# A change to a kernel

A Trainium2 kernel in raw Bass. Each change is traced through the code before it is run; then its result is given, and at the end why.

## The inputs

From the reference program:

~~~python
D_MODEL = 1024
BATCH = 1
SEQ = 256
DEPTH = 1
CHUNK = 64
MEM_LEN = 256
FOX_HEADS = 8
FOX_HEAD_DIM = 64
FOX_WIDTH = FOX_HEADS * FOX_HEAD_DIM
POOL_WIDTH = D_MODEL - FOX_WIDTH
POOL_WINDOWS = (2, 4, 8, 16)
POOL_GROUPS = len(POOL_WINDOWS)
POOL_GROUP_DIM = POOL_WIDTH // POOL_GROUPS
IN_COLS = 3 * FOX_WIDTH + POOL_WIDTH + FOX_HEADS
MEM_HEADS = 4
MEM_HEAD_DIM = 128
MEM_WIDTH = MEM_HEADS * MEM_HEAD_DIM
D_FF = ((-(-8 * D_MODEL // 3) + 255) // 256) * 256
Q_BLOCK = 128
EPS = 1e-6
DEPTH_2 = 2
N_A_LAYERS = DEPTH_2 // 2
N_B_LAYERS = DEPTH_2 - N_A_LAYERS
HEAD_DIM = 64
N_HEADS = D_MODEL // (2 * HEAD_DIM)
D_FF_2 = 2816
CONV_WIDTH = 3
NORM_EPS = 1e-6
_drawn_inputs = setup_inputs
def setup_inputs(seed=0):
    out = dict(first_inputs(seed))
    for name, value in second_inputs(seed + 1).items():
        if name != "x":
            out[name + "_2"] = value
    return out
def setup_inputs(seed=0):
    import zlib
    import numpy as np
    out = dict(_drawn_inputs(seed))
    spreads = {}
    factors = {'g_q_fox': 3.135,
     'g_k_fox': 3.151,
     'g_mem_q': 6.713,
     'g_mem_kv': 4.337,
     'g_q_mem': 6.553,
     'g_k_mem': 6.325,
     'g_ffn': 5.26,
     'kv_norm_g_2': 28.392,
     'attn_subln_g_2': 39.512,
     'norm_g_2': 6.601,
     'attn_lambda_2': 8.0}
    for name, (base, spread) in spreads.items():
        noise = np.random.default_rng([zlib.crc32(name.encode()), seed]).standard_normal(out[name].shape)
        drawn = base * np.exp(spread * noise) if base else spread * noise
        out[name] = __import__('jax').numpy.asarray(drawn.astype(out[name].dtype))
    for name, factor in factors.items():
        out[name] = (out[name] * factor).astype(out[name].dtype)
    return out
~~~

## The kernel

This version passes the check below. Parts that the changes do not touch are left out, as marked.

~~~python
import math
from contextlib import ExitStack
import numpy as np
import concourse.bass as bass
from concourse import mybir
F32 = mybir.dt.float32
F32R = mybir.dt.float32r
ALU = mybir.AluOpType
ACT = mybir.ActivationFunctionType
AX = mybir.AxisListType
P = 128
S = 256
TOKS = S // P
D = 1024
KD = D // P
HALF = 512
FOX_H, FOX_DH = 8, 64
MEM_H, MEM_DH = 4, 128
DIFF_H, DIFF_DH = 8, 64
FF = 2816
FJ = FF // 256
# ... lines 22 to 24 left out
RING = 3
UNIT = 2048
U_IN, U_MEMKV, U_OUT, U_MQ, U_MO = 0, 8, 12, 16, 18
U_FFN = (20, 53, 102, 135, 184)
U_CIN, U_COUT = 86, 98
U_K, U_Q0, U_V0, U_Q1, U_V1, U_O = 168, 172, 174, 176, 178, 180
UNITS = 217
# ... lines 32 to 42 left out
        _t += TOKS * _c // 2
CHUNKS = dict(XT_ORDER)
# ... lines 45 to 50 stand in the diff
G_N2, G_CONV, G_ROWS1 = 0, 96, 120
G_MIX, G_MEMKV, G_MEMQ, G_FFN, G_KV, G_POOL, G_SUB, G_QF, G_KF, G_QM, G_KM = (
# ... lines 53 to 55 left out
def n2(layer, i):
    return G_N2 + (layer * 6 + i) * KD
def build(nc, a, out):
# ... lines 59 to 62 left out
    with ctx:
        def sb(name, shape, dt=F32):
            return ctx.enter_context(nc.sbuf_tensor(name, shape, dt))
        def sem(name):
            return ctx.enter_context(nc.semaphore(name))
# ... lines 68 to 75 stand in the diff
        QT = sb("QT", [P, 8, S])
        KT = sb("KT", [P, 8, S])
        VD = sb("VD", [P, TOKS, D])
        memKT = VD[:, 0, :].rearrange("p (c t) -> p c t", c=MEM_H)
        memV = VD[:, 1, :].rearrange("p (t c) -> p t c", t=TOKS)
        yhi = sb("mem_T_hi", [P, KD, S], F32R)
# ... lines 82 to 89 stand in the diff
        gpost = sb("gpost", [P, D])
        gains = sb("gains", [P, 176])
        grow1 = sb("grow1", [P, P])
        grow2 = sb("grow2", [P, P])
        ident = sb("ident", [P, P])
# ... lines 95 to 99 left out
        SQ = tmp[:, :, :].rearrange("p t c -> p (t c)")
# ... lines 101 to 105 left out
        wf = sb("wf", [P, KD, FOX_H])
        wfhi = sb("wf_hi", [P, KD, FOX_H], F32R)
        wflo = sb("wf_lo", [P, KD, FOX_H], F32R)
        bf = sb("b_forget", [P, FOX_H])
        lamp = sb("lamp", [P, 4, DIFF_DH])
        lam4 = sb("lam4", [P, 4])
# ... lines 112 to 117 stand in the diff
        mhalf = sb("minus_half", [P, 16])
        fl = sb("forget", [P, 4, 16])
# ... lines 120 to 127 left out
        scores = [work[:, 384 * i:384 * i + 384] for i in range(4)]
        probs = [work[:, 1536 + 384 * i:1920 + 384 * i] for i in range(4)]
# ... lines 130 to 135 stand in the diff
                Z[:, :, 0:D].rearrange("p m (c t) -> p m c t", c=4)]
        mprobs = [work[:, 512 * i:512 * i + 512] for i in range(4)]
# ... lines 138 to 150 left out
        B = [ctx.enter_context(nc.psum_tensor(f"B{i}", [P, HALF], F32)) for i in range(6)]
        T = [ctx.enter_context(nc.psum_tensor(f"T{i}", [P, HALF], F32)) for i in range(2)]
        PAIR = [(B[0], B[1]), (B[2], B[3]), (B[4], B[5])]
        TURN = [T[0], T[1], B[4], B[5]]
        TURN_LATE = [T[0], T[1], B[2], B[3]]
# ... lines 156 to 161 stand in the diff
        w_loaded = [sem(f"w_loaded{s}") for s in range(RING)]
        w_hi, w_lo, w_used = sem("w_hi_written"), sem("w_lo_written"), sem("w_unit_used")
# ... lines 164 to 173 left out
        t_done, xt_hi, xt_lo = sem("chunk_turned"), sem("xt_hi_written"), sem("xt_lo_written")
        ssq, rstd = sem("row_squares_summed"), sem("row_rstd_ready")
        h_up = sem("h_part_updated")
# ... lines 177 to 196 left out
        kv_t, kv_hi, kv_lo = sem("kv_chunks_turned"), sem("kv_T_hi_written"), sem("kv_T_lo_written")
        q_t, q_hi, q_lo = sem("q_chunks_turned"), sem("q_T_hi_written"), sem("q_T_lo_written")
# ... lines 199 to 204 stand in the diff
                                                  sem("conv_taps_summed"), sem("conv_x_ready"))
        dve_step, pool_step = sem("dve_step"), sem("pool_step")
# ... lines 207 to 214 left out
        SLOTS = ((2, 3), (3, 2), (3, 3), (3, 2), (3, 2), (3, 3), (3, 2), (3, 2))
# ... lines 216 to 218 left out
        def _(sp):
# ... lines 220 to 228 left out
            def ffn(u0, w_gu, w_dn):
                gu = w_gu.rearrange("(k p) f -> p k f", p=P)
                def up(j, u, slot, k0):
                    r = raw[slot][:, :].rearrange("p (k c) -> p k c", k=4)
                    load(u, slot, [(r[:, :, 0:256], gu[:, k0:k0 + 4, bass.ds(j * 256, 256)]),
                                   (r[:, :, 256:512], gu[:, k0:k0 + 4, bass.ds(j * 256 + FF, 256)])])
                def down(j, u, slot):
                    rows = w_dn[bass.ds(j * 256, 256), :].rearrange("(k p) f -> p k f", p=P)
                    load(u, slot, [(raw[slot][:, D * k:D * k + D], rows[:, k, :]) for k in range(2)])
                up(0, u0, u0 % RING, 0)
                up(0, u0 + 1, (u0 + 1) % RING, 4)
                def step(i):
                    up(i + 1, u0 + 2 + 3 * i, (u0 + 2) % RING, 0)
                    up(i + 1, u0 + 3 + 3 * i, (u0 + 3) % RING, 4)
                    down(i, u0 + 4 + 3 * i, (u0 + 4) % RING)
                with sp.Fori(0, FJ - 2) as i:
                    step(i)
                step(FJ - 2)
                down(FJ - 1, u0 + 32, (u0 + 32) % RING)
# ... lines 248 to 279 left out
        def _(pool):
            steps = [0]
            def link(ins):
                steps[0] += 1
                ins.then_inc(pool_step, 1)
                pool.wait_ge(pool_step, steps[0])
# ... lines 286 to 315 left out
            def windows():
                pool.wait_ge(pt_out, 2)
                pool.wait_ge(pads_ok, 3)
                for g, w in enumerate(WINDOWS[:3]):
                    src = poolT[g]
                    for level in range(g + 1):
# ... lines 322 to 325 left out
                        src = dst
# ... lines 327 to 331 left out
            def rsqrt(dst, var, src, scale, eps, done):
                link(pool.tensor_scalar(var, src, scale, eps, ALU.mult, ALU.add))
                pool.tensor_tensor(dst, var, mhalf[:, 0:dst.shape[1]], ALU.pow).then_inc(done, 1)
            def row_stat(name):
                s = ST[name]
                for t in range(TOKS):
                    pool.wait_ge(ssq, 4 * s + 2 * t + 2)
# ... lines 339 to 344 stand in the diff
            row_stat("h0")
# ... lines 346 to 356 left out
            for t in range(TOKS):
                c = slice(t * MEM_H, t * MEM_H + MEM_H)
                pool.wait_ge(hn_sum, 3 + t + 1)
                link(pool.tensor_scalar(HV[:, 3, c], HS[:, 3, c], 1.0 / MEM_DH, EPS, ALU.mult, ALU.add))
                link(pool.tensor_tensor(HV[:, 3, c], HV[:, 3, c], mhalf[:, 0:MEM_H], ALU.pow))
                pool.tensor_tensor(HR[:, 3, c], HV[:, 3, c], RS[:, ST["h1"], t:t + 1].to_broadcast([P, MEM_H]),
                                   ALU.mult).then_inc(hn_r, 1)
# ... lines 364 to 369 stand in the diff
            for n, g in enumerate((2, 4)):
                pool.wait_ge(ev_a, EV_CIN + g + 1)
                pool.wait_ge(ev_d, EV_CIN + g + 1)
                pool.tensor_tensor(conv_places[g - 1], conv_places[g - 1], conv_places[g], ALU.mult).then_inc(conv_p, 1)
# ... lines 374 to 379 stand in the diff
            pool.wait_ge(w_used, U_COUT + 4)
            pool.wait_ge(alibi_ok, 1)
            pool.memset(qz_g[0][DIFF_DH:P, 0], 0.0).then_inc(qz_ok, 1)
            pool.wait_ge(qz_ok, 3)
# ... lines 384 to 389 stand in the diff
                    .then_inc(alibi_ok, 1)
            row_stat("y3")
# ... lines 392 to 394 left out
            pool.wait_ge(rstd, 2 * ST["h7"] + 2)
# ... lines 396 to 399 left out
            for p in range(4):
# ... lines 401 to 404 left out
                link(pool.tensor_tensor(e, l0, l0, ALU.mult))
                pool.tensor_scalar(epsl[:, c], epsl[:, c], SUB_M * EPS, 0.0, ALU.mult, ALU.add).then_inc(eps_l, 1)
                pool.wait_ge(hn_sum, HN_D + p + 1)
                pool.tensor_tensor(HR[:, 4, c], HV[:, 4, c], mhalf[:, 0:4], ALU.pow).then_inc(hn_r, 1)
# ... lines 409 to 414 stand in the diff
            act.dma_start(ident[:, :], a["c_ident"]).then_inc(in_id, 16)
# ... lines 416 to 418 left out
            def split(u, slot, n):
                act.wait_ge(w_loaded[slot], 32 * (n + 1))
                if not (isinstance(u, int) and u < RING):
                    act.wait_ge(w_used, u - RING + 1)
                act.activation(whi[slot][:, :], raw[slot][:, :], ACT.Copy).then_inc(w_hi, 1)
            def split_at(*units):
                for u in units:
                    if u < UNITS:
                        split(u, u % RING, u // RING)
            def turned_hi(name, gain_cols, t, k0=0, k1=KD):
                for k in range(k0, min(k1, CHUNKS[name])):
                    if k % 2 == 0:
                        act.wait_ge(t_done, TD[name] + (t * CHUNKS[name] + k) // 2 + 1)
                    g = gain_cols(k)
# ... lines 433 to 444 stand in the diff
                tok_squares(stat, lambda t, half: h[:, t, half * HALF:half * HALF + HALF], t, waits)
            def sum_squares(stat, reader, u_last, late_split=None, gain=0, pairs=PAIR):
                tok_squares(stat, lambda t, half: pairs[half][t][:, :], 0,
                            [(tok0_done, 2 * H_UP[reader] + half + 1) for half in range(2)])
                if late_split is not None:
# ... lines 450 to 458 left out
            def evac(e, u_last, dst, pair, stat):
                act.wait_ge(w_used, u_last + 1)
                act.wait_ge(rstd, 2 * ST[stat] + 1)
                act.activation(dst, pair[0][:, :], ACT.Copy, scale=RS[:, ST[stat], 0:1]).then_inc(ev_a, 1)
# ... lines 463 to 473 left out
            def mem_round_hi(r):
                t, k0 = r // 2, 4 * (r % 2)
                act.wait_ge(mem_t, r + 1)
                for j in range(4):
                    g = G_MEMKV + k0 + j
                    act.activation(yhi[:, k0 + j, t * P:t * P + P], T[1][:, j * P:j * P + P], ACT.Copy,
                                   scale=gains[:, g:g + 1]).then_inc(mem_hi, 1)
# ... lines 481 to 486 left out
            def fox_queries_out():
                act.wait_ge(ht, 2 * HT_QF + 1)
                act.wait_ge(qz_ok, 2)
                for m in range(2):
                    r = slice(m * FOX_DH, m * FOX_DH + FOX_DH)
                    ins = act.activation(qz_g[0][r, m, 0:2, :], T[0][r, :].rearrange("p (c t) -> p c t", c=2), ACT.Copy,
                                         scale=gains[r, G_QF:G_QF + 1])
# ... lines 494 to 548 left out
            for i in range(FOX_H):
# ... lines 550 to 573 left out
                elif i == 6:
# ... lines 575 to 577 left out
                    for g in range(4):
                        act.activation(xhi[:, 4 + g, :], B[g // 2][:, g % 2 * S:g % 2 * S + S], ACT.Copy,
                                       scale=gains[:, G_POOL + g:G_POOL + g + 1]).then_inc(pool_hi, 1)
# ... lines 581 to 591 left out
            def mem_queries_out():
                act.wait_ge(ht, 2 * HT_QM + 1)
                act.activation(QT[:, 0:4, 0:P], T[0][:, :].rearrange("p (c t) -> p c t", c=4), ACT.Copy,
                               scale=gains[:, G_QM:G_QM + 1]).then_inc(ht_a, 1)
            for t in range(TOKS):
                act.wait_ge(*((w_used, U_MQ + 2) if t else (mq_tok0, 1)))
                act.wait_ge(rstd, 2 * ST["h1"] + t + 1)
                act.wait_ge(hn_sum, 3)
                act.activation(SQ[:, t * HALF:t * HALF + HALF], PAIR[0][t][:, :], ACT.Square,
                               scale=RS[:, ST["h1"], t:t + 1]).then_inc(hn_sq, 1)
# ... lines 602 to 604 left out
            for i in range(MEM_H + 1):
                if i < MEM_H:
                    act.wait_ge(at_x, M_X + i + 1)
                    for t in range(TOKS):
                        col = 2 * i + t
                        act.activation(mprobs[i][:, t * S:t * S + S], B[i][:, t * S:t * S + S], ACT.Exp,
# ... lines 611 to 613 left out
                if i == 2:
# ... lines 615 to 667 stand in the diff
            turned("cin", lambda k: n2(0, 2) + k, U_CIN, lambda t: h_squares("h4", "cin", t))
            def conv_evac(g):
                evac(EV_CIN + g, U_CIN + 2 * g + 1, conv_places[g][:, 0, :], PAIR[g % 3], "h4")
            def conv_u_out(p):
# ... lines 672 to 678 left out
                for k in (2 * p, 2 * p + 1):
                    ins = act.activation(convx[:, k, :], u[:, k % 2, :], ACT.Copy,
                                         scale=gains[:, G_CONV + 16 + k:G_CONV + 17 + k])
# ... lines 682 to 711 left out
            def q_round_hi(j):
                act.wait_ge(q_t, j + 1)
                for c in range(2):
                    g = n2(1, 2) + 2 * j + c
                    ins = act.activation(xhi[:, 2 * j + c, :], T[j % 2][:, c * S:c * S + S], ACT.Copy,
                                         scale=gains[:, g:g + 1])
# ... lines 718 to 805 left out
        def _(dve):
            steps = [0]
            def link(ins):
                steps[0] += 1
                ins.then_inc(dve_step, 1)
                dve.wait_ge(dve_step, steps[0])
            def split(u, slot):
                dve.wait_ge(w_hi, u + 1)
                dve.tensor_tensor(wlo[slot][:, :], raw[slot][:, :], whi[slot][:, :].bitcast(F32), ALU.subtract)\
                    .then_inc(w_lo, 1)
            def split_at(*units):
                for u in units:
                    if u < UNITS:
                        split(u, u % RING)
# ... lines 820 to 839 left out
            def evac(e, u_last, dst, pair, stat):
                dve.wait_ge(w_used, u_last + 1)
                dve.wait_ge(rstd, 2 * ST[stat] + 2)
                dve.tensor_scalar(dst, pair[1][:, :], RS[:, ST[stat], 1:2], None, ALU.mult).then_inc(ev_d, 1)
# ... lines 844 to 847 left out
            def head_scale(n, x, heads, dh):
                dve.wait_ge(hn_r, n + 1)
                v = x.rearrange("p t (h d) -> p t h d", d=dh)
                for t in range(TOKS):
                    r = HR[:, n, t * heads:(t + 1) * heads].unsqueeze(2).to_broadcast([P, heads, dh])
                    dve.tensor_tensor(v[:, t], v[:, t], r, ALU.mult).then_inc(hn_x, 1)
            def heads_out(n, dst, gain_col=None, scale=1.0, bank=T[1]):
                dve.wait_ge(ht, 2 * n + 2)
# ... lines 856 to 866 stand in the diff
                else:
                    dve.wait_ge(h_up, h_ready(reader, 0, 1))
# ... lines 869 to 875 stand in the diff
                    c = slice(half * HALF, half * HALF + HALF)
                    dve.scalar_tensor_tensor(out=h[:, t, c], in0=tmp[:, half, :], scalar=RS[:, ST[stat], t:t + 1],
                                             in1=h[:, t, c], op0=ALU.mult, op1=ALU.add).then_inc(h_up, 1)
# ... lines 879 to 898 left out
            def widest_window():
                src = poolT[3]
                for level in range(4):
# ... lines 902 to 904 left out
                    src = dst
# ... lines 906 to 915 left out
            def fox_max(i):
# ... lines 917 to 919 left out
                for t, c0, c1 in ((0, 0, 128), (1, 128, 384)):
                    dve.scalar_tensor_tensor(out=scores[i % 4][:, c0:c1], in0=B[i % 2][:, c0:c1],
                                             scalar=cn[:, t, i:i + 1], in1=foxmask[:, c0:c1], op0=ALU.add,
                                             op1=ALU.add).then_inc(at_m, 1)
# ... lines 924 to 926 left out
            turned("x", lambda k: G_MIX + k, U_IN, late_split="between")
# ... lines 928 to 933 stand in the diff
            dve.wait_ge(gain_ok, 6)
            dve.wait_ge(wf_hi_s, 1)
            dve.tensor_tensor(wflo[:, :, :], wf[:, :, :], wfhi[:, :, :].bitcast(F32), ALU.subtract).then_inc(wf_lo_s, 1)
# ... lines 937 to 939 left out
            for i in range(2):
                link(dve.tensor_tensor(work[:, 64 * i:64 * i + DIFF_DH], lamp[:, 2 * i, :], lamp[:, 2 * i + 1, :], ALU.mult))
                dve.reduce_sum(lam4[:, i:i + 1], work[:, 64 * i:64 * i + DIFF_DH], AX.X).then_inc(lam_ok, 1)
# ... lines 943 to 946 left out
            for t in range(TOKS):
                dve.scalar_tensor_tensor(out=f2[:, t, :], in0=T[1][:, 8 * t:8 * t + 8], scalar=RS[:, ST["h0"], t:t + 1],
                                         in1=bf[:, :], op0=ALU.mult, op1=ALU.add).then_inc(f_out, 1)
# ... lines 950 to 1049 left out
            for t in range(TOKS):
                c = slice(t * MEM_H, t * MEM_H + MEM_H)
                dve.wait_ge(hn_sq, 3 + t + 1)
                dve.tensor_reduce(HS[:, 3, c], SQ[:, t * HALF:t * HALF + HALF].rearrange("p (h d) -> p h d", d=MEM_DH),
                                  AX.X, ALU.add).then_inc(hn_sum, 1)
                dve.wait_ge(hn_r, 3 + t + 1)
                dve.tensor_tensor(Z[:, t, 0:HALF].rearrange("p (h d) -> p h d", d=MEM_DH),
                                  PAIR[0][t][:, :].rearrange("p (h d) -> p h d", d=MEM_DH),
                                  HR[:, 3, c].unsqueeze(2).to_broadcast([P, MEM_H, MEM_DH]), ALU.mult).then_inc(hn_x, 1)
            dve.wait_ge(ht, 2 * HT_QM + 2)
            dve.tensor_scalar(QT[:, 0:4, P:2 * P], T[1][:, :].rearrange("p (c t) -> p c t", c=4), gains[:, G_QM:G_QM + 1],
                              None, ALU.mult).then_inc(ht_d, 1)
            for i in range(MEM_H):
# ... lines 1063 to 1065 left out
                dve.tensor_reduce(nmax[:, 2 * i:2 * i + 2], B[i][:, :].rearrange("p (t c) -> p t c", t=2), AX.X,
                                  ALU.max, negate=True).then_inc(at_x, 1)
# ... lines 1068 to 1079 stand in the diff
            def ffn(f, stat, reader, gain, update=lambda t: None, late_split=None, kv=False):
# ... lines 1081 to 1123 stand in the diff
            def conv_taps(p):
                dve.wait_ge(conv_u, p + 1)
# ... lines 1126 to 1295 left out
        def _(pe):
# ... lines 1297 to 1304 left out
            def product(bank, s, c, k, t, first, last, hi=xhi, lo=xlo):
                x = slice(t * P, t * P + P)
                pe.matmul(bank[:, :], lo[:, k, x], whi[s][:, c], start=first, stop=False)
                pe.matmul(bank[:, :], hi[:, k, x], wlo[s][:, c], start=False, stop=False)
                return pe.matmul(bank[:, :], hi[:, k, x], whi[s][:, c], start=False, stop=last)
            def columns(k):
                return slice(k % 4 * HALF, k % 4 * HALF + HALF)
# ... lines 1312 to 1589 left out
            for t in range(TOKS):
                for half in range(2):
                    for k in range(4):
                        if t == 0:
                            pe.wait_ge(w_lo, U_MO + half + 1)
# ... lines 1595 to 1673 stand in the diff
                down(last % RING, 1, 0, last=True)
                down(last % RING, 1, 1, last=True).then_inc(w_used, 1)
            ffn(0, "ffn0", h_waits("ffn0"))
            ffn(1, "ffn1", h_waits("ffn1"))
            first_group(U_CIN, "cin", PAIR[0], h, h_waits("cin"))
            def conv_feed(p, is_b):
                if not is_b:
                    pe.wait_ge(conv_p, p // 2 + 1)
                    src = Z[:, :, 512:1024] if p < 2 else Z[:, :, 1536:2048]
                    if p >= 2:
                        pe.wait_ge(conv_x, p - 1)
                else:
                    evacuated(EV_CIN + (0 if p < 2 else 5))
                    src = Z[:, :, 0:512] if p < 2 else nat[:, :, 512:1024]
# ... lines 1688 to 1898 left out
    ones = np.float32(1.0)
# ... lines 1900 to 1928 left out
~~~

## The check

Each version is built for the chip and then run in the instruction-level simulator with its race detector on. The run must end, and the outputs must be finite and agree with the reference within bounds. A version can fail by a data race, a semaphore race, a deadlock, NaN or inf, wrong values, a read of memory that it has not written, or a refusal by the build. The simulator fills memory that was never written with NaN and refuses most reads of bytes that still belong to an earlier tile.

## Change 1, to the kernel above

~~~diff
--- before.py
+++ after.py
@@ -45,6 +45,8 @@
 ST = {n: i for i, n in enumerate(["h0", "mem", "h1", "h2", "h3", "y0", "h4", "y1", "h5", "y2", "h6", "y3",
                                   "h7", "y4", "h8", "y5"])}
 MEAN = {n: 4.0 if n in ("y0", "y2", "y3", "y5") else 1.0 for n in ST}
+FFN_STAT = ("h2", "h3", "h5", "h6", "h8")
+FFN_OF = {"y0": 1, "y2": 2, "y3": 3, "y5": 4}
 H_UP = {n: i for i, n in enumerate(["mq", "ffn0", "ffn1", "cin", "ffn2", "ffn3", "q", "ffn4", "out"])}
 def h_ready(reader, t, half):
     return 4 * H_UP[reader] + 2 * t + half + 1
@@ -68,8 +70,8 @@
         raw = [sb(f"w_raw{s}", [P, UNIT]) for s in range(RING)]
         whi = [sb(f"w_hi{s}", [P, UNIT], F32R) for s in range(RING)]
         wlo = [sb(f"w_lo{s}", [P, UNIT], F32R) for s in range(RING)]
-        xhi = sb("xt_hi", [P, KD, S], F32R)
-        xlo = sb("xt_lo", [P, KD, S], F32R)
+        xx = sb("xt", [P, KD, 2, S], F32R)
+        xlo, xhi = xx[:, :, 0, :], xx[:, :, 1, :]
         h = sb("h", [P, TOKS, D])
         nat = sb("nat", [P, TOKS, D])
         Z = sb("Z", [P, TOKS, 4 * HALF])
@@ -82,8 +84,8 @@
         ylo = sb("mem_T_lo", [P, KD, S], F32R)
         ahi = sb("act_hi", [P, 2 * S], F32R)
         alo = sb("act_lo", [P, 2 * S], F32R)
-        last_hi = xhi[:, KD - 2:KD, :].rearrange("p k t -> p (k t)")
-        last_lo = xlo[:, KD - 2:KD, :].rearrange("p k t -> p (k t)")
+        act_hi2, act_lo2 = [v[:, :].rearrange("p (k t) -> p k t", k=2) for v in (ahi, alo)]
+        last_hi, last_lo = xhi[:, KD - 2:KD, :], xlo[:, KD - 2:KD, :]
         work = sb("work", [P, 4096])
         junk = sb("junk", [P, HALF])
         tmp = sb("tmp", [P, TOKS, HALF])
@@ -112,6 +114,7 @@
         SS = sb("row_squares", [P, len(ST), TOKS, 2])
         SV = sb("row_var", [P, len(ST), TOKS])
         RS = sb("row_rstd", [P, len(ST), TOKS])
+        RQ = sb("row_rstd_for_squares", [P, len(FFN_STAT), TOKS])
         HS = sb("head_squares", [P, 5, 16])
         HV = sb("head_var", [P, 5, 16])
         HR = sb("head_rstd", [P, 5, 16])
@@ -130,6 +133,10 @@
         pT = [work[:, 3072 + 512 * i:3584 + 512 * i] for i in range(2)]
         gate = work[:, 0:512].rearrange("p (t c) -> p t c", t=2)
         actn = work[:, 512:1024].rearrange("p (t c) -> p t c", t=2)
+        gate_s, gate_f, act_f = work[:, 2304:2816], work[:, 2816:3328], work[:, 3328:3840]
+        up_s = work[:, 0:512]
+        rb, rdiag = SQ[:, 0:S], SQ[:, S:2 * S]
+        ones = grow1
         uT = work[:, 1024:1024 + 4 * (S + 2)].rearrange("p (k t) -> p k t", k=4)
         convx = QT
         qz_g = [QT[:, :, :].rearrange("p (c m) t -> p m c t", m=2),
@@ -156,6 +163,8 @@
         def turn_banks(name):
             return TURN_LATE if name == "ffn4" else TURN
         GU = PAIR[2]
+        CB = [B[4], B[5], T[0], T[1]]
+        AT, RB = B[2], B[3]
         FILL = PAIR[1]
         OUTP = (PAIR[1], PAIR[0])
         AO = (PAIR[0], PAIR[2])
@@ -199,6 +208,10 @@
         ao_t, ao_hi, ao_lo = sem("head_pair_turned"), sem("head_pair_T_hi_written"), sem("head_pair_T_lo_written")
         qz_ok = sem("query_halves_zeroed")
         lam_ok = sem("lambda_ready")
+        ones_ok, rd_ok, rb_done, rb_ok = sem("ones_ready"), sem("rstd_diag_ready"), sem("rstd_row_done"), sem("rstd_row_out")
+        rq_ok = sem("rstd_for_squares_ready")
+        gsum_ok = sem("gate_T_summed")
+        gs_ok, us_ok, si_ok, fa_ok = (sem("gate_T_scaled"), sem("up_T_summed"), sem("gate_T_silu"), sem("act_T_ready"))
         gate_ok, act_ok, act_t, act_hi, act_lo = (sem("gate_ready"), sem("act_ready"), sem("act_turned"),
                                                   sem("act_hi_written"), sem("act_lo_written"))
         conv_p, conv_t, conv_u, conv_c, conv_x = (sem("conv_product_ready"), sem("conv_turned"), sem("conv_u_out"),
@@ -339,6 +352,10 @@
                     v = SV[:, s, t:t + 1]
                     link(pool.tensor_scalar(v, SS[:, s, t, 0:1], SS[:, s, t, 1:2], MEAN[name] * EPS, ALU.add, ALU.add))
                     pool.tensor_tensor(RS[:, s, t:t + 1], v, mhalf[:, 0:1], ALU.pow).then_inc(rstd, 1)
+            def rstd_for_squares(f):
+                s = ST[FFN_STAT[f]]
+                pool.wait_ge(rstd, 2 * s + 2)
+                pool.tensor_scalar(RQ[:, f, :], RS[:, s, :], math.sqrt(4.0 / D), 0.0, ALU.mult, ALU.add).then_inc(rq_ok, 1)
             def head_stat(n, count, dh, m=1.0):
                 pool.wait_ge(hn_sum, n + 1)
                 rsqrt(HR[:, n, 0:count], HV[:, n, 0:count], HS[:, n, 0:count], m / dh, m * EPS, hn_r)
@@ -364,6 +381,7 @@
             row_stat("h2")
             post_gain(0, 0, 1)
             row_stat("h3")
+            rstd_for_squares(1)
             row_stat("y0")
             post_gain(1, 0, 3)
             row_stat("h4")
@@ -374,6 +392,7 @@
             row_stat("y1")
             post_gain(2, 0, 5)
             row_stat("h5")
+            rstd_for_squares(2)
             row_stat("y2")
             post_gain(3, 1, 1)
             pool.tensor_copy(distr[:, :], dist[:, :]).then_inc(alibi_ok, 1)
@@ -384,6 +403,7 @@
             pool.memset(qz_g[0][0:DIFF_DH, 1], 0.0).then_inc(qz_ok, 1)
             pool.wait_ge(qz_ok, 4)
             row_stat("h6")
+            rstd_for_squares(3)
             pool.wait_ge(w_used, U_FFN[3] + 32)
             for i in range(DIFF_H):
                 pool.tensor_scalar(slopeI[i // 4][:, i % 4, :], ident[:, :], slopes[i], 0.0, ALU.mult, ALU.add)\
@@ -409,6 +429,7 @@
             row_stat("y4")
             post_gain(5, 1, 5)
             row_stat("h8")
+            rstd_for_squares(4)
             row_stat("y5")
         @block.scalar
         def _(act):
@@ -433,12 +454,15 @@
                     act.activation(xhi[:, k, t * P:t * P + P], turn_banks(name)[k // 2][:, (k % 2) * P:(k % 2) * P + P], ACT.Copy,
                                    scale=gains[:, g:g + 1]).then_inc(xt_hi, 1)
             def tok_squares(stat, src, t, waits):
+                if stat in FFN_OF:
+                    act.wait_ge(rq_ok, FFN_OF[stat])
+                scale = RQ[:, FFN_OF[stat], t:t + 1] if stat in FFN_OF else math.sqrt(MEAN[stat] / D)
                 for half in range(2):
                     if waits:
                         act.wait_ge(*waits[half])
                     if ST[stat] or half or t:
                         act.wait_ge(ssq, 4 * ST[stat] + 2 * t + half)
-                    act.activation(junk[:, :], src(t, half), ACT.Square, scale=math.sqrt(MEAN[stat] / D),
+                    act.activation(junk[:, :], src(t, half), ACT.Square, scale=scale,
                                    accum_out=SS[:, ST[stat], t, half:half + 1]).then_inc(ssq, 1)
             def h_squares(stat, reader, t):
                 waits = [(in_x[t], 16)] * 2 if reader == "x" else [(h_up, h_ready(reader, t, half)) for half in range(2)]
@@ -615,53 +639,71 @@
                     split_at(19)
             turned("mo", lambda k: G_ONE, U_MO)
             split_at(21)
-            def kv_round_hi(r):
+            def kv_round_hi(r, bank):
                 t, k0 = r // 2, 4 * (r % 2)
                 act.wait_ge(kv_t, r + 1)
                 for j in range(4):
                     g = G_KV + k0 + j
-                    ins = act.activation(yhi[:, k0 + j, t * P:t * P + P], T[1][:, j * P:j * P + P], ACT.Copy,
+                    ins = act.activation(yhi[:, k0 + j, t * P:t * P + P], bank[:, j * P:j * P + P], ACT.Copy,
                                          scale=gains[:, g:g + 1])
                 ins.then_inc(kv_hi, 1)
             def ffn(f, stat, reader, gain, k0=0, kv=False):
                 u0 = U_FFN[f]
                 v = u0 + 2
                 turned(reader, lambda k: gain + k, u0, lambda t: h_squares(stat, reader, t), k0)
-                def gate_of(j, u, pair):
-                    act.wait_ge(w_used, u + 1)
-                    if not (isinstance(j, int) and j == 0 and f == 0):
-                        act.wait_ge(act_ok, 2 * (FJ * f + j))
+                def rstd_diag():
                     for t in range(TOKS):
-                        act.activation(gate[:, t, :], pair[t][:, 0:256], ACT.Silu,
+                        act.activation(rdiag[:, t * P:t * P + P], ident[:, :], ACT.Copy,
+                                       scale=RS[:, ST[stat], t:t + 1]).then_inc(rd_ok, 1)
+                def gate_tok():
+                    act.wait_ge(w_used, u0 + 2)
+                    if f:
+                        act.wait_ge(act_t, f)
+                    for t in range(TOKS):
+                        act.activation(gate[:, t, :], PAIR[0][t][:, 0:256], ACT.Silu,
                                        scale=RS[:, ST[stat], t:t + 1]).then_inc(gate_ok, 1)
-                def act_out(j, hi=ahi[:, :]):
-                    act.wait_ge(act_t, FJ * f + j + 1)
-                    act.activation(hi, T[0][:, :], ACT.Copy).then_inc(act_hi, 1)
+                def rstd_row_out():
+                    act.wait_ge(rb_done, f + 1)
+                    act.activation(rb, RB[:, 0:S], ACT.Copy).then_inc(rb_ok, 1)
+                def act_tok_hi():
+                    act.wait_ge(act_t, f + 1)
+                    act.activation(ahi[:, :], AT[:, :], ACT.Copy).then_inc(act_hi, 1)
+                def silu_T(n):
+                    act.wait_ge(gs_ok, n + 1)
+                    act.activation(gate_f, gate_s, ACT.Silu).then_inc(si_ok, 1)
+                def act_T_hi(n, hi=act_hi2):
+                    act.wait_ge(fa_ok, n + 1)
+                    act.activation(hi, act_f.rearrange("p (k t) -> p k t", k=2), ACT.Copy).then_inc(act_hi, 1)
+                n0 = (FJ - 1) * f
                 split_at(u0 + 3)
                 act.wait_ge(rstd, 2 * ST[stat] + 2)
-                gate_of(0, u0 + 1, PAIR[0])
-                def step(i, last=False, rounds=False):
-                    split(v + 3 * i + 2, (v + 2) % RING, i + (v + 2) // RING)
-                    act_out(i)
+                rstd_diag()
+                gate_tok()
+                split_at(v + 2)
+                rstd_row_out()
+                act_tok_hi()
+                if kv:
+                    kv_round_hi(0, RB)
+                def step(i, rounds=False):
+                    split(v + 3 * i + 3, (v + 3) % RING, i + (v + 3) // RING)
                     if rounds:
-                        kv_round_hi(0)
-                    split(v + 3 * i + 3, (v + 3) % RING, i + (v + 3) // RING)
-                    gate_of(i + 1, v + 3 * i + 1, GU)
-                    if rounds:
-                        kv_round_hi(1)
-                    if not (last and v + 3 * i + 4 >= UNITS):
-                        split(v + 3 * i + 4, (v + 4) % RING, i + (v + 4) // RING)
-                    if rounds:
-                        kv_round_hi(2)
+                        kv_round_hi(1, AT)
+                    silu_T(n0 + i)
+                    split(v + 3 * i + 4, (v + 4) % RING, i + (v + 4) // RING)
+                    act.wait_ge(w_used, v + 3 * i + 3)
+                    act_T_hi(n0 + i)
+                    split(v + 3 * i + 5, (v + 5) % RING, i + (v + 5) // RING)
                 if kv:
-                    step(0, rounds=True)
+                    step(0, True)
                 with act.Fori(1 if kv else 0, FJ - 2) as i:
                     step(i)
-                step(FJ - 2, True)
-                act_out(FJ - 1, last_hi)
-                if kv:
-                    kv_round_hi(3)
-                split_at(u0 + 34)
+                split_at(u0 + 32)
+                silu_T(n0 + FJ - 2)
+                act_T_hi(n0 + FJ - 2, last_hi)
+                for t in range(TOKS):
+                    if kv:
+                        kv_round_hi(2 + t, T[t])
+                    split_at(u0 + 33 + t)
             ffn(0, "h2", "ffn0", G_FFN)
             ffn(1, "h3", "ffn1", n2(0, 0))
             sum_squares("y0", "cin", U_FFN[1] + 32)
@@ -856,11 +898,15 @@
                 g = scale if gain_col is None else gains[:, gain_col:gain_col + 1]
                 dve.tensor_scalar(dst, bank[:, :].rearrange("p (c t) -> p c t", c=2), g, None, ALU.mult)\
                     .then_inc(ht_d, 1)
-            def h_update(reader, u_last, t, pairs=PAIR):
+            def h_update(reader, u_last, t, pairs=PAIR, stat=None):
                 for half in range(2):
                     dve.wait_ge(*((w_used, u_last + 1) if t else (tok0_done, 2 * H_UP[reader] + half + 1)))
                     part = h[:, t, half * HALF:half * HALF + HALF]
-                    dve.tensor_tensor(part, part, pairs[half][t][:, :], ALU.add).then_inc(h_up, 1)
+                    if stat is None:
+                        dve.tensor_tensor(part, part, pairs[half][t][:, :], ALU.add).then_inc(h_up, 1)
+                    else:
+                        dve.scalar_tensor_tensor(out=part, in0=pairs[half][t][:, :], scalar=RS[:, ST[stat], t:t + 1],
+                                                 in1=part, op0=ALU.mult, op1=ALU.add).then_inc(h_up, 1)
             def post_update(b, stat, reader, t, pairs=PAIR):
                 if t == 0:
                     dve.wait_ge(post_in, 16 * (b + 1))
@@ -869,7 +915,12 @@
                 for half in range(2):
                     c = slice(half * HALF, half * HALF + HALF)
                     dve.wait_ge(ssq, 4 * ST[stat] + 2 * t + half + 1)
-                    ins = dve.tensor_tensor(tmp[:, half, :], pairs[half][t][:, :], gpost[:, c], ALU.mult)
+                    if stat in FFN_OF:
+                        r = RS[:, ST[FFN_STAT[FFN_OF[stat]]], t:t + 1]
+                        ins = dve.scalar_tensor_tensor(out=tmp[:, half, :], in0=pairs[half][t][:, :], scalar=r,
+                                                       in1=gpost[:, c], op0=ALU.mult, op1=ALU.mult)
+                    else:
+                        ins = dve.tensor_tensor(tmp[:, half, :], pairs[half][t][:, :], gpost[:, c], ALU.mult)
                 link(ins)
                 dve.wait_ge(rstd, 2 * ST[stat] + t + 1)
                 for half in range(2):
@@ -928,6 +979,7 @@
             dve.wait_ge(gain_T, 2)
             dve.tensor_copy(gains[:, 0:G_ROWS1], T[0][:, 0:G_ROWS1]).then_inc(gain_ok, 1)
             dve.tensor_copy(gains[:, G_ROWS1 + 8:G_ROWS1 + G_ROWS2], T[0][:, 136:128 + G_ROWS2]).then_inc(gain_ok, 1)
+            dve.memset(ones[:, :], 1.0).then_inc(ones_ok, 1)
             dve.wait_ge(gain_ok, 4)
             for g, dh in ((G_QF, FOX_DH), (G_QM, MEM_DH)):
                 dve.tensor_scalar(gains[:, g:g + 1], gains[:, g:g + 1], dh ** -0.5, None, ALU.mult).then_inc(gain_ok, 1)
@@ -1068,12 +1120,12 @@
             split_at(19)
             values_out(M_E, 8, M_R, MEM_H, MEM_DH)
             turned("mo", lambda k: G_ONE, U_MO)
-            def kv_round_lo(r):
+            def kv_round_lo(r, bank):
                 t, k0 = r // 2, 4 * (r % 2)
                 dve.wait_ge(kv_hi, r + 1)
                 for j in range(4):
                     g, x = G_KV + k0 + j, slice(t * P, t * P + P)
-                    ins = dve.scalar_tensor_tensor(out=ylo[:, k0 + j, x], in0=T[1][:, j * P:j * P + P],
+                    ins = dve.scalar_tensor_tensor(out=ylo[:, k0 + j, x], in0=bank[:, j * P:j * P + P],
                                                    scalar=gains[:, g:g + 1], in1=yhi[:, k0 + j, x].bitcast(F32),
                                                    op0=ALU.mult, op1=ALU.subtract)
                 ins.then_inc(kv_lo, 1)
@@ -1081,43 +1133,68 @@
                 u0 = U_FFN[f]
                 v = u0 + 2
                 turned(reader, lambda k: gain + k, u0, update, late_split)
-                def act_of(j, pair):
+                def act_tok():
                     for t in range(TOKS):
-                        dve.wait_ge(gate_ok, 2 * (FJ * f + j) + t + 1)
-                        dve.scalar_tensor_tensor(out=actn[:, t, :], in0=pair[t][:, 256:512],
-                                                 scalar=RS[:, ST[stat], t:t + 1], in1=gate[:, t, :],
-                                                 op0=ALU.mult, op1=ALU.mult).then_inc(act_ok, 1)
-                def act_out(j, hi=ahi[:, :], lo=alo[:, :]):
+                        dve.wait_ge(gate_ok, 2 * f + t + 1)
+                        dve.tensor_tensor(actn[:, t, :], PAIR[0][t][:, 256:512], gate[:, t, :], ALU.mult)\
+                            .then_inc(act_ok, 1)
+                def act_tok_lo():
+                    dve.wait_ge(act_hi, FJ * f + 1)
+                    dve.tensor_tensor(alo[:, :], AT[:, :], ahi[:, :].bitcast(F32), ALU.subtract).then_inc(act_lo, 1)
+                def gate_T(n, u):
+                    dve.wait_ge(w_used, u + 1)
+                    for c in range(2):
+                        ins = dve.tensor_reduce(gate_s[:, c * S:c * S + S], CB[c][:, :].rearrange("p (g t) -> p t g", g=2),
+                                                AX.X, ALU.add)
+                    ins.then_inc(gsum_ok, 1)
+                    dve.wait_ge(gsum_ok, n + 1)
+                    dve.tensor_tensor(gate_s.rearrange("p (k t) -> p k t", k=2),
+                                      gate_s.rearrange("p (k t) -> p k t", k=2),
+                                      rb.unsqueeze(1).to_broadcast([P, 2, S]), ALU.mult).then_inc(gs_ok, 1)
+                    for c in range(2):
+                        ins = dve.tensor_reduce(up_s[:, c * S:c * S + S],
+                                                CB[2 + c][:, :].rearrange("p (g t) -> p t g", g=2), AX.X, ALU.add)
+                    ins.then_inc(us_ok, 1)
+                def act_T(n):
+                    dve.wait_ge(si_ok, n + 1)
+                    dve.wait_ge(us_ok, n + 1)
+                    dve.tensor_tensor(act_f, up_s, gate_f, ALU.mult).then_inc(fa_ok, 1)
+                def act_T_lo(j, hi=act_hi2, lo=act_lo2):
                     dve.wait_ge(act_hi, FJ * f + j + 1)
-                    dve.tensor_tensor(lo, T[0][:, :], hi.bitcast(F32), ALU.subtract).then_inc(act_lo, 1)
+                    dve.tensor_tensor(lo, act_f.rearrange("p (k t) -> p k t", k=2), hi.bitcast(F32), ALU.subtract)\
+                        .then_inc(act_lo, 1)
+                n0 = (FJ - 1) * f
                 split_at(u0 + 3)
-                dve.wait_ge(rstd, 2 * ST[stat] + 2)
-                act_of(0, PAIR[0])
-                def step(i, last=False, rounds=False):
-                    split(v + 3 * i + 2, (v + 2) % RING)
-                    act_out(i)
+                act_tok()
+                split_at(v + 2)
+                act_tok_lo()
+                dve.wait_ge(rb_ok, f + 1)
+                if kv:
+                    kv_round_lo(0, RB)
+                def step(i, rounds=False):
                     if rounds:
-                        kv_round_lo(0)
+                        kv_round_lo(1, AT)
+                    gate_T(n0 + i, v + 3 * i + 1)
                     split(v + 3 * i + 3, (v + 3) % RING)
-                    act_of(i + 1, GU)
-                    if rounds:
-                        kv_round_lo(1)
-                    if not (last and v + 3 * i + 4 >= UNITS):
-                        split(v + 3 * i + 4, (v + 4) % RING)
-                    if rounds:
-                        kv_round_lo(2)
+                    act_T(n0 + i)
+                    split(v + 3 * i + 4, (v + 4) % RING)
+                    act_T_lo(i + 1)
+                    split(v + 3 * i + 5, (v + 5) % RING)
                 if kv:
-                    step(0, rounds=True)
+                    step(0, True)
                 with dve.Fori(1 if kv else 0, FJ - 2) as i:
                     step(i)
-                step(FJ - 2, True)
-                act_out(FJ - 1, last_hi, last_lo)
-                if kv:
-                    kv_round_lo(3)
-                split_at(u0 + 34)
+                gate_T(n0 + FJ - 2, u0 + 30)
+                split_at(u0 + 32)
+                act_T(n0 + FJ - 2)
+                act_T_lo(FJ - 1, last_hi, last_lo)
+                for t in range(TOKS):
+                    if kv:
+                        kv_round_lo(2 + t, T[t])
+                    split_at(u0 + 33 + t)
             ffn(0, "h2", "ffn0", G_FFN, lambda t: h_update("ffn0", U_MO + 1, t),
                 late_split="between")
-            ffn(1, "h3", "ffn1", n2(0, 0), lambda t: h_update("ffn1", U_FFN[0] + 32, t))
+            ffn(1, "h3", "ffn1", n2(0, 0), lambda t: h_update("ffn1", U_FFN[0] + 32, t, stat="h2"))
             turned("cin", lambda k: n2(0, 2) + k, U_CIN, lambda t: post_update(0, "y0", "cin", t))
             def conv_evac(g):
                 evac(EV_CIN + g, U_CIN + 2 * g + 1, conv_places[g][:, 1, :], PAIR[g % 3], "h4")
@@ -1595,79 +1672,96 @@
                         pe.wait_ge(xt_lo, XT["mo"] + 4 * t + k + 1)
                         ins = product(PAIR[half][t], (U_MO + half) % RING, columns(k), k, t, k == 0, k == 3)
                     ins.then_inc(w_used if t else tok0_done, 1)
-            def kv_round(r):
+            def kv_round(r, bank):
                 t, k0 = r // 2, 4 * (r % 2)
                 if r:
                     pe.wait_ge(kv_lo, r)
                 for j in range(4):
-                    ins = pe.transpose(T[1][:, j * P:j * P + P], h[:, t, (k0 + j) * P:(k0 + j) * P + P], ident[:, :])
+                    ins = pe.transpose(bank[:, j * P:j * P + P], h[:, t, (k0 + j) * P:(k0 + j) * P + P], ident[:, :])
                 ins.then_inc(kv_t, 1)
             def ffn(f, reader, waits, kv=False):
                 u0 = U_FFN[f]
                 first_group(u0, reader, PAIR[0], h, waits)
-                def up_unit(u, slot, k0):
+                def up_unit(u, slot, k0, first=False):
                     pe.wait_ge(w_lo, u + 1)
                     for k in range(k0, k0 + 4):
-                        for t in range(TOKS):
-                            ins = product(GU[t], slot, columns(k), k, t, k == 0, k == KD - 1)
+                        for c in range(4):
+                            w = slice(k % 4 * HALF + c * P, k % 4 * HALF + c * P + P)
+                            pe.matmul(CB[c][:, :], whi[slot][:, w], xx[:, k, :, :].rearrange("p g t -> p (g t)"),
+                                      start=k == 0, stop=False)
+                            ins = pe.matmul(CB[c][:, S:2 * S], wlo[slot][:, w], xhi[:, k, :], start=False,
+                                            stop=k == KD - 1)
+                        if kv and k == 5 and first:
+                            kv_round(1, AT)
                     ins.then_inc(w_used, 1)
                 def down(slot, t, half, first=False, last=False):
-                    hi, lo = (last_hi, last_lo) if last else (ahi, alo)
+                    hi, lo = (last_hi, last_lo) if last else (act_hi2, act_lo2)
                     for k in range(2):
                         c = slice(k * D + half * HALF, k * D + half * HALF + HALF)
-                        x = slice((2 * k + t) * P, (2 * k + t) * P + P)
+                        x = slice(t * P, t * P + P)
                         o = PAIR[half][t][:, :]
-                        pe.matmul(o, lo[:, x], whi[slot][:, c], start=first and k == 0, stop=False)
-                        pe.matmul(o, hi[:, x], wlo[slot][:, c], start=False, stop=False)
-                        ins = pe.matmul(o, hi[:, x], whi[slot][:, c], start=False, stop=last and k == 1)
+                        pe.matmul(o, lo[:, k, x], whi[slot][:, c], start=first and k == 0, stop=False)
+                        pe.matmul(o, hi[:, k, x], wlo[slot][:, c], start=False, stop=False)
+                        ins = pe.matmul(o, hi[:, k, x], whi[slot][:, c], start=False, stop=last and k == 1)
                     return ins
                 def down_ready(u, j):
                     pe.wait_ge(w_lo, u + 1)
                     pe.wait_ge(act_lo, FJ * f + j + 1)
-                def turn_act(j):
-                    pe.wait_ge(act_ok, 2 * (FJ * f + j) + 2)
+                def rstd_row():
+                    pe.wait_ge(rd_ok, 2 * f + 2)
+                    pe.wait_ge(ones_ok, 1)
+                    for t in range(TOKS):
+                        ins = pe.matmul(RB[:, t * P:t * P + P], ones[:, :], rdiag[:, t * P:t * P + P], start=True,
+                                        stop=True)
+                    ins.then_inc(rb_done, 1)
+                def turn_act():
+                    pe.wait_ge(act_ok, 2 * f + 2)
                     for k in range(2):
                         for t in range(TOKS):
-                            ins = pe.transpose(T[0][:, (2 * k + t) * P:(2 * k + t) * P + P],
+                            ins = pe.transpose(AT[:, (2 * k + t) * P:(2 * k + t) * P + P],
                                                actn[:, t, k * P:k * P + P], ident[:, :])
                     ins.then_inc(act_t, 1)
                 v = u0 + 2
-                def up(i, first):
-                    if not first:
-                        pe.wait_ge(act_ok, 2 * (FJ * f + i) + 2)
+                n0 = (FJ - 1) * f
+                up_unit(v, v % RING, 0)
+                rstd_row()
+                turn_act()
+                if kv:
+                    pe.wait_ge(rb_ok, f + 1)
+                    kv_round(0, RB)
+                if kv:
+                    pe.wait_ge(act_lo, FJ * f + 1)
+                up_unit(v + 1, (v + 1) % RING, 4, True)
+                down_ready(v + 2, 0)
+                if kv:
+                    pe.wait_ge(kv_lo, 2)
+                for t in range(TOKS):
+                    for half in range(2):
+                        ins = down((v + 2) % RING, t, half, True)
+                ins.then_inc(w_used, 1)
+                def step(i):
+                    pe.wait_ge(us_ok, n0 + i)
                     up_unit(v + 3 * i, v % RING, 0)
-                    turn_act(i)
                     up_unit(v + 3 * i + 1, (v + 1) % RING, 4)
-                def down_step(i, first):
                     down_ready(v + 3 * i + 2, i)
                     for t in range(TOKS):
                         for half in range(2):
-                            ins = down((v + 2) % RING, t, half, first)
+                            ins = down((v + 2) % RING, t, half)
                     ins.then_inc(w_used, 1)
-                if kv:
-                    up_unit(v, v % RING, 0)
-                    turn_act(0)
-                    kv_round(0)
-                    up_unit(v + 1, (v + 1) % RING, 4)
-                    kv_round(1)
-                    down_step(0, True)
-                    kv_round(2)
-                else:
-                    up(0, True)
-                    down_step(0, True)
                 with pe.Fori(1, FJ - 2) as i:
-                    up(i, False)
-                    down_step(i, False)
-                up(FJ - 2, False)
-                if kv:
-                    kv_round(3)
+                    step(i)
+                pe.wait_ge(us_ok, n0 + FJ - 2)
+                up_unit(u0 + 29, (u0 + 29) % RING, 0)
+                up_unit(u0 + 30, (u0 + 30) % RING, 4)
                 u, last = u0 + 31, u0 + 32
                 down_ready(u, FJ - 2)
-                down(u % RING, 0, 0)
-                down(u % RING, 0, 1)
-                turn_act(FJ - 1)
-                down(u % RING, 1, 0)
-                down(u % RING, 1, 1).then_inc(w_used, 1)
+                for t in range(TOKS):
+                    for half in range(2):
+                        ins = down(u % RING, t, half)
+                    if kv:
+                        pe.wait_ge(us_ok, n0 + FJ - 1)
+                        kv_round(2 + t, T[t])
+                ins.then_inc(w_used, 1)
                 down_ready(last, FJ - 1)
                 down(last % RING, 0, 0, last=True).then_inc(tok0_done, 1)
                 down(last % RING, 0, 1, last=True).then_inc(tok0_done, 1)
~~~

### Trace

1. The hunks, in order.
- Tables `FFN_STAT` and `FFN_OF` are added.
- `xhi` and `xlo` become the two halves of one `xx`.
- `last_hi`/`last_lo` become 3-D views, and `act_hi2`/`act_lo2` are views of `ahi`/`alo`.
- `RQ` is a new tensor of 40 bytes per partition.
- New work places are `gate_s`, `gate_f`, `act_f` (2304 to 3840) and `up_s` (0:512). `rb` and `rdiag` lie in `SQ`, and `ones` is `grow1`.
- The banks are `CB` = B4, B5, T0, T1, with `AT` = B2 and `RB` = B3. Ten semaphores are added.
- Pool gets `rstd_for_squares`.
- ACT gets a new square scale and a new FFN with transposed chunks. DVE gets matching FFN steps and a scale by rstd in the updates.
- PE gets weights-stationary up products, `rstd_row`, and relocated kv rounds.

2. Arithmetic of the up product. For each c, `whi` times `[xlo|xhi]` fills 512 columns with `start=k == 0`, and `wlo` times `xhi` adds into S:2S. The `tensor_reduce` over g gives hi·lo + hi·hi + lo·hi, the old three terms. Each c has its own bank, so no start flag clears another group. The offset `k % 4 * HALF + c * P` makes c=0,1 gate features and c=2,3 up features, matching the 256/256 load. The output is features by tokens, which `down` needs as its stationary operand.

3. Where did rstd go? The gate is scaled (per token by ACT for chunk 0, by `rb` later). The up part is not, so the down output lacks a factor r[token]. `h_update(... stat="h2")` restores it for ffn0. `post_update` multiplies by `RS[FFN_STAT[...]]`, and the squares use `RQ` = r·sqrt(4/D). All four names in `FFN_OF` have MEAN 4. The pairs h3/y0, h5/y2, h6/y3 and h8/y5 agree, and `rq_ok` reaches 1, 2, 3, 4 in that order. DVE drops its own rstd wait, but `gate_ok` comes from ACT after `act.wait_ge(rstd, 2 * ST[stat] + 2)`, so RS is ordered.

4. The `rb` row. `ones.T @ rdiag` gives r[n] on every partition. Two start=True writes go to disjoint columns of B3, and the second clears only bits, so the data stays. `ones` is set after `gain_T` 2, hence after the transposes that fill the gain banks, and PE waits `ones_ok`. `rdiag` has `rd_ok` 2f+2, and DVE waits `rb_ok`. `SQ` aliases `tmp`, whose `post_update` readers are the h updates that feed this rstd. The next `tmp` writes are DVE's own, after the last `gate_T`.

5. Banks B2 and B3 are also down outputs. Could `down(first)` overwrite `AT` or `RB` too early? `down_ready(v + 2, 0)` waits `act_lo` FJ·f+1. DVE issues that after `act_hi`, and ACT, a strict FIFO, ran `rstd_row_out` before `act_tok_hi`. Both banks are read by then. B0 and B1 were read before `act_ok`, which precedes `act_t`. ACT reads B1 while DVE reads B0, because DVE waits `gate_ok` per token, so there is no collision.

6. `CB` reuse. The first `up_unit(v)` follows the first group, which the turned data feeds, so turn readers have finished. Trip i=1 waits `us_ok` n0+1, set after chunk index n0 has been summed from all four banks. Trip 5 waits n0+5, and the tail waits n0+9. DVE reads after `w_used` v+3i+2, the count after both up units. The last `gate_T` waits u0+31, the count after unit u0+30. This closes.

7. SBUF staging.
- `gate_s`: two reduces, `gsum_ok` on the second, then a wait before the in-place multiply. DVE rewrites it only after `si_ok`.
- `gate_f`: ACT rewrites it after a later `gs_ok`, behind DVE's `act_T` in order.
- `act_f`: its ACT reader is covered by `act_hi`, and its DVE reader by the `gsum_ok` wait in the next `gate_T`.
- `up_s`: `us_ok` is waited in `act_T`.
- `ahi`: chunk i+1 is written after `w_used` v+3i+3, when down i has finished. `alo` follows `act_hi`.
- `last_hi` lands in xhi k=6,7 only after the w_used count u0+31, so no up product still reads it.

8. Counts. Per FFN, `act_hi` and `act_lo` rise by 1+10 = 11 = FJ. `gs`, `us`, `si` and `fa` rise by 10, matching n0 = 10f. The splits are v+2, then v+3i+3..5 for i=0..8 (up to u0+31), then u0+32, 33 and 34. For f=4 those end at 217 and 218, which `u < UNITS` skips. ACT and DVE give the same order.

9. Deadlock, middle trip i=4. PE up v+12 and v+13 and down v+14 need splits made in trip 3, and `act_lo` from trip 3's `act_T_lo(4)`. ACT's split v+15 needs unit v+12, `silu_T` needs DVE's `gate_T`, split v+16 needs unit v+13, and the hi write needs down v+14. DVE asks for these in the same order. No cycle appears.

10. The kv rounds. Round 0 goes to B3 after `rb_ok`. Round 1 goes to B2 after `act_lo` and `kv_lo` 1, inside `up_unit(v + 1)` but in another bank. `kv_lo` 2 is waited before down. Rounds 2 and 3 use T0 and T1 after `us_ok` n0+10, with `kv_lo` 2 and 3. ACT's split u0+32 comes before them and needs only count u0+30. Its split u0+34 needs count u0+32, whose increment sits on the last down matmul. The four rounds still total 4. The next turns into T0/T1 need h updates, which DVE issues after `kv_round_lo(3)`.

11. Pool writes `slopeI` after `w_used` U_FFN[3]+32. Formerly all work reads of the FFN had ended by then. Now `act_f` may still be read, since down u0+31 no longer follows the last activation. Does `slopeI` lie in work[3328:3840]? Its definition is left out, so this stays unconfirmed. If it sits in `ahi`/`alo`, that count is exactly their release and still holds, because the last chunk uses `last_hi`. Whether other residents of work 2304 to 3840 stand in left-out lines is likewise unconfirmed.

12. Legality. New DVE operations have at most one PSUM input. `RQ` is computed by Pool from SBUF, and ACT takes it as a [P,1] scale. Outputs to PSUM are fp32 with 512 columns at most. Left-out users of `xhi` might flatten k and t, but the printed ones do not. SBUF grows by only 40 bytes.

13. Weighing. No printed line gives a fault. The riskiest new access is the first down write over `AT`/`RB`, closed by `pe.wait_ge(act_lo, FJ * f + j + 1)` and ACT's order. The residual risk is a race on unseen aliases of `work`. The forecast is a pass.

Verdict before the run: it passes the check (chance of passing: 80 in 100).

### Result

The version passed the check.

## Why change 1 passed

A near version failed with a data race:

~~~text
RaceCondition: Single-core race (core 0)
READ(work) without proper synchronization with prior op WRITE(work) which is DVE instruction #225, but this READ is only synchronized with DVE instructions through #222.
Prior Instruction I-2556 : DVE TensorReduce wait:S[w_unit_used]>=R[DVE_tmp_2553] out=[dt.float32@work_set+2304:[[4096, 128], [1, 256]]] in=[dt.float32@B4_set:[[512, 128], [1, 256], [256, 2]]] op=AluOpType.add axis=AxisListType.X 
[cut]
~~~

From that version to this one:

~~~diff
--- before.py
+++ after.py
@@ -211,4 +211,5 @@
         ones_ok, rd_ok, rb_done, rb_ok = sem("ones_ready"), sem("rstd_diag_ready"), sem("rstd_row_done"), sem("rstd_row_out")
         rq_ok = sem("rstd_for_squares_ready")
+        gsum_ok = sem("gate_T_summed")
         gs_ok, us_ok, si_ok, fa_ok = (sem("gate_T_scaled"), sem("up_T_summed"), sem("gate_T_silu"), sem("act_T_ready"))
         gate_ok, act_ok, act_t, act_hi, act_lo = (sem("gate_ready"), sem("act_ready"), sem("act_turned"),
@@ -1146,5 +1147,6 @@
                         ins = dve.tensor_reduce(gate_s[:, c * S:c * S + S], CB[c][:, :].rearrange("p (g t) -> p t g", g=2),
                                                 AX.X, ALU.add)
-                    link(ins)
+                    ins.then_inc(gsum_ok, 1)
+                    dve.wait_ge(gsum_ok, n + 1)
                     dve.tensor_tensor(gate_s.rearrange("p (k t) -> p k t", k=2),
                                       gate_s.rearrange("p (k t) -> p k t", k=2),
~~~

The easiest place to break was the same-engine pair in DVE's `gate_T`: two `tensor_reduce` instructions write `gate_s`, then a `tensor_tensor` reads it in place. It runs inside `dve.Fori`.

The near version ordered the pair by `link(ins)`. That helper takes its wait value from `steps[0] += 1`, a Python count fixed when the body is traced. Each trip increments `dve_step` again, while the wait value stays the same, so on later trips it is already met.

The message fits. The write at `work_set+2304`, read from `B4_set`, is the c=0 reduce, DVE #225; the reader is ordered only through #222. The reader's line is cut, and it is likely that multiply. The trip is not printed.

This version uses `ins.then_inc(gsum_ok, 1)` and `dve.wait_ge(gsum_ok, n + 1)`, where n is `n0 + i`. `gate_T` runs 10 times per FFN and `n0 = (FJ - 1) * f` is 10f, so every trip waits for its own count. The increment on the second reduce also covers the first.

That this same-engine read after write needs synchronization comes from the message, and that the engine's own DRAIN does not make such a pair safe comes from the Vector engine page of the Trainium skill. The frozen count comes from the code.

The trace in hindsight. Step 7 names the deciding lines ("`gsum_ok` on the second, then a wait"), but neither it nor step 8 counts `gsum_ok` over the trips or contrasts it with `link` in a loop. Step 13 ranks another access as the riskiest.

Step 4 is false in "The next `tmp` writes are DVE's own". After `ffn(0)` the update is `h_update` with `stat="h2"`, which writes no `tmp`. The next printed write there is ACT's `rdiag` for `ffn(1)`, held back by its `rstd` wait behind DVE's h updates.

Step 11 (the place of `slopeI` and whether `work` has other residents in left-out lines) and step 12 (left-out users of `xhi`) rested on lines not printed. The pass settles both for the simulator; on a chip they are not run.

To carry over. When a same-engine write and read go into a hardware loop, check that the wait value between them advances with the loop index; a helper that counts in Python at build time orders nothing on later trips.
